# A change to a kernel

A Trainium2 kernel in raw Bass. Each change is traced through the code before it is run; then its result is given, and at the end why.

## The inputs

From the reference program:

~~~python
D_MODEL = 1024
BATCH = 1
SEQ = 128
DEPTH = 2
DEC_BATCH = 1
DEC_SEQ = 256
PAST_LEN = 128
GRID_W = 64
N_HEAD_A = 4
HD_A = 64
DV_A = 2 * HD_A
WIDTH_A = N_HEAD_A * DV_A
N_HEAD_B = 4
DK_B = 128
DV_B = 128
WIDTH_B = N_HEAD_B * DV_B
N_HEAD_C = 8
N_KV_C = 2
HD_C = 64
WIDTH_C = N_HEAD_C * HD_C
N_BRANCH = 3
D_FF = 2816
CHUNK = 64
Q_BLOCK = 128
ROPE_THETA = 10000.0
EPS = 1e-6
COL_SIZES = (
    N_HEAD_A * 2 * HD_A, N_HEAD_A * 2 * HD_A, WIDTH_A,
    N_HEAD_B * DK_B, WIDTH_B, N_HEAD_B * DK_B, N_HEAD_B * DK_B, WIDTH_B,
    WIDTH_C, N_KV_C * HD_C, N_KV_C * HD_C,
    N_BRANCH * D_MODEL,
)
COL_SPLITS = tuple(int(s) for s in np.cumsum(COL_SIZES)[:-1])
D_IN = int(sum(COL_SIZES))
kernel_name = 'hybrid_diffusion_prefix_trunk_step'
_drawn_inputs = setup_inputs
def setup_inputs(seed: int = 0) -> dict:
    key = jax.random.key(seed)
    ks = jax.random.split(key, 32)
    nrm = jax.random.normal
    f32 = jnp.float32
    d = D_MODEL
    return {
        'x_prompt': nrm(ks[0], (BATCH, SEQ, d), f32),
        'x_sample': nrm(ks[1], (DEC_BATCH, DEC_SEQ, d), f32),
        'c': nrm(ks[2], (DEC_BATCH, d), f32),
        'cache_a_k': nrm(ks[3], (DEC_BATCH, DEPTH, PAST_LEN, N_HEAD_A, 2 * HD_A), f32),
        'cache_a_v': nrm(ks[4], (DEC_BATCH, DEPTH, PAST_LEN, N_HEAD_A, DV_A), f32),
        'state_hgrn': nrm(ks[5], (DEC_BATCH, DEPTH, 2, N_HEAD_B, DK_B, DV_B), f32),
        'cache_c_k': nrm(ks[6], (DEC_BATCH, DEPTH, PAST_LEN, N_KV_C, HD_C), f32),
        'cache_c_v': nrm(ks[7], (DEC_BATCH, DEPTH, PAST_LEN, N_KV_C, HD_C), f32),
        'c_ctx': nrm(ks[8], (d,), f32),
        'ada_w': nrm(ks[9], (DEPTH, d, 9 * d), f32) * d ** -0.5,
        'ada_b': 0.02 * nrm(ks[10], (DEPTH, 9 * d), f32),
        'norm_pre': 1.0 + 0.05 * nrm(ks[11], (DEPTH, 3, d), f32),
        'norm_post': 1.0 + 0.05 * nrm(ks[12], (DEPTH, 3, d), f32),
        'ffn_gate': nrm(ks[13], (DEPTH, 2, d, D_FF), f32) * d ** -0.5,
        'ffn_up': nrm(ks[14], (DEPTH, 2, d, D_FF), f32) * d ** -0.5,
        'ffn_down': nrm(ks[15], (DEPTH, 2, D_FF, d), f32) * D_FF ** -0.5,
        'w_in': nrm(ks[16], (DEPTH, d, D_IN), f32) * d ** -0.5,
        'diff_lambda': 0.1 * nrm(ks[17], (DEPTH, 4, HD_A), f32),
        'diff_subln': 1.0 + 0.05 * nrm(ks[18], (DEPTH, DV_A), f32),
        'hgrn_lb': 0.5 * nrm(ks[19], (2, DEPTH, N_HEAD_B * DK_B), f32),
        'hgrn_gnorm': 1.0 + 0.05 * nrm(ks[20], (DEPTH, DV_B), f32),
        'gqa_qnorm': 1.0 + 0.05 * nrm(ks[21], (DEPTH, HD_C), f32),
        'gqa_knorm': 1.0 + 0.05 * nrm(ks[22], (DEPTH, HD_C), f32),
        'w_branch_a': nrm(ks[23], (DEPTH, WIDTH_A, d), f32) * WIDTH_A ** -0.5,
        'w_branch_b': nrm(ks[24], (DEPTH, WIDTH_B, d), f32) * WIDTH_B ** -0.5,
        'w_branch_c': nrm(ks[25], (DEPTH, WIDTH_C, d), f32) * WIDTH_C ** -0.5,
        'w_out': nrm(ks[26], (DEPTH, d, d), f32) * d ** -0.5,
    }
def setup_inputs(seed=0):
    import zlib
    import numpy as np
    out = dict(_drawn_inputs(seed))
    spreads = {}
    factors = {'state_hgrn': 8.0, 'gqa_qnorm': 8.0}
    for name, (base, spread) in spreads.items():
        noise = np.random.default_rng([zlib.crc32(name.encode()), seed]).standard_normal(out[name].shape)
        drawn = base * np.exp(spread * noise) if base else spread * noise
        out[name] = __import__('jax').numpy.asarray(drawn.astype(out[name].dtype))
    for name, factor in factors.items():
        out[name] = (out[name] * factor).astype(out[name].dtype)
    return out
~~~

## The kernel

This version passes the check below. Parts that the changes do not touch are left out, as marked.

~~~python
from collections import namedtuple
from contextlib import ExitStack
import math
import numpy as np
import concourse.bass as bass
from concourse import mybir
D, SEQ, LAT, DEPTH, PAST = 1024, 128, 256, 2, 128
T = SEQ + LAT
NB = T // 128
KT = D // 128
FF = 2816
FT = FF // 128
HA, HB, HC, KVC = 4, 4, 8, 2
# ... lines 14 to 27 left out
Unit = namedtuple("Unit", "kind nk width src dest k0 first last rhs tag n raw raw_turn split split_turn")
# ... lines 29 to 33 left out
    def next(self, key, count=1):
        self.n[key] = self.n.get(key, 0) + count
        return self.n[key]
    def value(self, key, back=0):
        return self.n.get(key, 0) - back
def build(nc, io, out):
    f32, f32r, u8 = mybir.dt.float32, mybir.dt.float32r, mybir.dt.uint8
    ALU, ACT, AX = mybir.AluOpType, mybir.ActivationFunctionType, mybir.AxisListType
    MUL, ADD, SUB = ALU.mult, ALU.add, ALU.subtract
    ds = bass.ds
    base = 16512
    def at(name, shape, dt, offset):
        size = (int(np.prod(shape[1:])) * (1 if dt == u8 else 4) + 31) // 32 * 32
        return nc.alloc_sbuf_tensor_at(name, shape, dt, offset=offset), offset + size
# ... lines 48 to 57 left out
    x_out, _ = at("x_out", [128, NB, D], f32, R)
    proj, r = at("proj", [128, P_TILES, T], f32, R)
    s_in, r = at("s_in", [128, 2, HB, 128], f32, r)
    s_mid, r = at("s_mid", [128, 2, HB, 128], f32, r)
# ... lines 62 to 94 left out
    x_rows, o = at("x_rows", [128, NB, D], f32, o)
# ... lines 96 to 103 left out
    v_nat, o = at("v_nat", [128, NB, 512], f32, o)
# ... lines 105 to 124 left out
    a_sq = in_proj("a_sq", AV, 4, f32)
    a_rt = in_proj("a_rt", AK, 4, f32)
    W0 = o = Y
    dec = []
    for b in range(2):
        t_, o = at(f"dec{b}", [128, 2 * T], f32, o)
        dec.append(t_)
    lev_k, lev_q = [], []
    for b in range(2):
        t_, o = at(f"lev_k{b}", [128, 2 * T], f32, o)
        lev_k.append(t_)
        lev_q.append(at(f"lev_q{b}", [128, 2 * T], f32, R + (CQ + 2 * b) * T * 4)[0])
    W1 = o
    scores, o = at("scores", [128, HB * T], f32, o)
    v_b, o = at("v_b", [128, NB, HB, 128], f32, o)
    b_f, o = at("b_f", [128, HB * T], f32, o)
    b_b, o = at("b_b", [128, HB * T], f32, o)
    assert o == Y_END
    k_sum, _ = at("k_sum", [128, HB * T], f32, W1)
    scan_b, _ = at("scan_b", [128, HB * T], f32, S_IN)
    q_st, o = at("q_st", [128, 2, HB, LAT], f32, W0)
    k_st, o = at("k_st", [128, HB, 256], f32, o)
    assert o == W1
    o_sq, o = at("o_sq", [128, HB, T], f32, W0)
    o_rt, o = at("o_rt", [128, HB, T], f32, o)
    assert o == W1
    k_bn, r = [], 0
    for b in range(2):
        t_, r = at(f"k_bn{b}", [128, HB, 2, 128], f32, R + (BFF + 4 * b) * T * 4)
        s_, r = at(f"s_out{b}", [128, HB, 128], f32, r)
        k_bn.append((t_, s_))
    o = Y_END
    con, o = at("con", [128, C_N], f32, o)
    masks, o = at("masks", [128, len(LEVELS), 128], u8, o)
    o = (o + 31) // 32 * 32
    reset, o = at("reset", [128, T], f32, o)
    vec, o = at("vec", [128, DEPTH, V_ROWS], f32, o)
    misc, o = at("misc", [128, M_ROWS], f32, o)
    mod, o = at("mod", [128, MOD_TILES, 2], f32, o)
    tick, o = at("tick", [128, 1], f32, o)
    tick_a, o = at("tick_a", [128, 1], f32, o)
    c_col, o = at("c_col", [128, KT, 32], f32, o)
    mA, o = at("mA", [128, KT, 2], f32, o)
    mB, o = at("mB", [128, KT, 2], f32, o)
    mG, o = at("mG", [128, KT, 2], f32, o)
    eps, o = at("eps", [128, 1], f32, o)
    lam_s, o = at("lam_s", [128, DEPTH, 2], f32, o)
    neg_lam, o = at("neg_lam", [128, DEPTH], f32, o)
    lb, o = at("lb", [128, DEPTH, 2, HB], f32, o)
    omlb, o = at("omlb", [128, DEPTH, 2, HB], f32, o)
    lb_d, o = at("lb_d", [128, 2, HB], f32, o)
    sub_g, o = at("sub_g", [128, DEPTH], f32, o)
    qn_g, o = at("qn_g", [128, DEPTH], f32, o)
    one_l, o = at("one_l", [128, 8], f32, o)
    lbl, o = at("lbl", [128, 2, 2, HB], f32, o)
    nmax, o = at("nmax", [128, 2, 2], f32, o)
# ... lines 181 to 186 stand in the diff
    head_ones, swap = con[:, C_HEAD:C_HEAD + 128], con[:, C_SWAP:C_SWAP + 128]
    with ExitStack() as ctx:
        def pb(name, shape):
            return ctx.enter_context(nc.psum_tensor(name, shape, f32))
        X = [pb("X0", [128, 2, 512]), pb("X1", [128, 2, 512])]
        Ab = pb("Ab", [128, 512])
        S5, S6, S7 = pb("S5", [128, 512]), pb("S6", [128, 512]), pb("S7", [128, 512])
        G = [Ab, S7, S5, S6]
        MOD = [Ab, S7, S6]
        def sem(name):
            return ctx.enter_context(nc.semaphore(name))
        loaded = [sem(f"loaded{s}") for s in range(RAW + HOLD)]
        hi_ready = [sem(f"hi_ready{s}") for s in range(SPLIT)]
        lo_ready = [sem(f"lo_ready{s}") for s in range(SPLIT)]
        first_in = [sem(f"first_in{n}") for n in range(16)]
        unit_done = [sem(f"unit_done{s}") for s in range(SPLIT)]
        x_free = [sem("x0_free"), sem("x1_free")]
        g_free = [sem(f"g{b}_free") for b in range(4)]
        names = ("const_in table_in mask_in rows_in lam_in_s lam_ready x_in xs_in rows_turned vec_ready c_ready c_zero x_turned x_copied x_ready "
                 "x_sq_ready y_sq_ready y_added sum_ready root_ready norm_ready hh_ready h_ready silu_ready act_ready "
                 "dve_step act_step half_done gate_ready gate_free sum_made mg_hi_ready ada_used ada_copied mod_taken "
                 "proj_ready ctx_in nat_ready nat_copied nat_out swap_ready rope_done scores_ready max_ready "
                 "probs_ready comb_ready turned_ready turned_copied out_ready out_taken "
                 "o_sq_ready o_sum_ready o_root_ready br_ready br_hi_ready split_ready "
                 "c_sq_ready c_sum_ready c_raw_ready c_root_ready a_ln_ready c_norm_done dup_ready dup_copied "
                 "rec_gate_ready f_ready logf_ready diag_in lev_free dec_ready exp_ready lev_ready lev_prod lev_taken "
                 "st_in st_exp q_dec_ready k_dec_ready kn_ready kn_copied st_ready st_taken o_ready o_taken bg_ready "
                 "sig_ready acc_ready mg_ready y_turned y_out_ready rows_out_ready stored_a stored_c stored_s stored_y s_in_s ctx_c_in v_ready c_keys_ready").split()
        S = {n: sem(n) for n in names}
        block = ctx.enter_context(nc.Block())
        ITEMS = [(l, half) for l in range(len(LEVELS)) for half in range(2)]
        STEPS = [(h, b) for h in range(4) for b in range(NB)]
        def keys_of(b):
            return [0] if b == 0 else [3, 1, 2]
        def weight(w, L, r0, nk, col, width, f=None):
            v = w[ds(L, 1), r0:r0 + nk * 128, ds(col, width)] if f is None else \
                w[ds(L, 1), f, r0:r0 + nk * 128, ds(col, width)]
            return v.rearrange("l (k p) c -> p (l k) c", p=128)
        def halves(L, w, col, dest, rhs, tag, tiles=KT, f=None):
            return [Unit("w", min(4, tiles - k0), 256, weight(io[w], L, k0 * 128, min(4, tiles - k0), col, 256, f), dest, k0,
                         k0 == 0, k0 + 4 >= tiles, rhs, tag, 0, 0, 0, 0, 0) for k0 in range(0, tiles, 4)]
        def ada(L, m0, m1):
            return [Unit("ada", 1, 1024, weight(io["ada_w"], L, k * 128, 1, m * 1024, 1024), 0, k, k == 0, k == KT - 1, "c", m,
                         0, 0, 0, 0, 0) for m in range(m0, m1) for k in range(KT)]
        def tile(L, col, tag):
            return Unit("w", KT, 128, weight(io["w_in"], L, 0, KT, col, 128), 0, 0, True, True, "h", tag, 0, 0, 0, 0, 0)
        def branch(L, b, i):
            return Unit("w", 4, 256, weight(io[f"w_branch_{'abc'[b]}"], L, 0, 4, i * 256, 256), 0, 0, True, True, ("br", b),
                        (f"y{'abc'[b]}", i), 0, 0, 0, 0, 0)
        def between(units, riders, first=0, rest=0):
            out_, n, r = units[:first], len(units) - first - rest, len(riders)
            for j, u in enumerate(units[first:]):
                out_.append(u)
                out_ += riders[j * r // n:(j + 1) * r // n]
            return out_
        def paired(units):
# ... lines 243 to 274 left out
        for L in range(DEPTH):
# ... lines 276 to 314 left out
        for name, units in PHASES.items():
            if name[1][:3] != "gap":
                continue
# ... lines 318 to 334 left out
        for name, j in ALL:
            u = PHASES[name][j]
            if u.kind == "ada":
                if name not in READERS:
                    late.append((SPLIT, name, j))
                continue
# ... lines 341 to 370 left out
                        return place[:, n, :]
                    n -= size
            return raw[:, u.raw, 0:u.nk * u.width]
        def slot(t, u):
            return t[:, u.split, 0:u.nk * u.width]
        @block.sync
        def _(sp):
            seen = Seen()
            def stream(n0, n1):
                for u in ALL[n0:n1]:
                    if u.raw >= RAW:
                        reader = READERS[u.raw_turn][u.raw - RAW]
                        sp.wait_ge(unit_done[reader.split], reader.split_turn + 1)
                    elif u.raw_turn:
                        before = RING[u.raw_turn * RAW + u.raw - RAW]
                        if before.kind == "w":
                            sp.wait_ge(lo_ready[before.split], before.split_turn + 1)
                        else:
                            sp.wait_ge(S["ada_used"], before.n + 1)
                    sp.dma_start(raw_of(u).rearrange("p (k c) -> p k c", c=u.width), u.src).then_inc(loaded[u.raw], 16)
            sp.dma_start(con[:, 0:C_DUP], io["consts"][:, 0:C_DUP]).then_inc(S["const_in"], 16)
            sp.dma_start(rows[0:V_ROWS, 0:DEPTH, :], io["vec_rows"].rearrange("l r c -> r l c")).then_inc(S["rows_in"], 16)
            for name, r0, n, c0, w in (("c_ctx", M_CTX, KT, 0, 128), ("c", M_C, KT, 0, 128), ("hgrn_lb", M_LB, 16, 0, 128),
                                       ("diff_subln", M_SUB, 2, 0, 128), ("hgrn_gnorm", M_GN, 2, 0, 128),
                                       ("gqa_qnorm", M_QN, 2, 0, 64), ("gqa_qnorm", M_QN, 2, 64, 64),
                                       ("gqa_knorm", M_KN, 2, 0, 64), ("gqa_knorm", M_KN, 2, 64, 64)):
                sp.dma_start(rows[r0:r0 + n, 2, c0:c0 + w], io[name]).then_inc(S["rows_in"], 16)
            sp.dma_start(x_rows[:, 0, :], io["x_prompt"][0]).then_inc(S["x_in"], 16)
            sp.dma_start(x_rows[:, 1:3, :], io["x_sample"][0].rearrange("(b p) c -> p b c", p=128)).then_inc(S["xs_in"], 16)
            for n, u in enumerate(PHASES["first"]):
                if n == 12:
                    stream(0, 2)
                sp.dma_start(raw_of(u).rearrange("p (k c) -> p k c", c=u.width), u.src).then_inc(first_in[u.n], 16)
            stream(2, RAW)
            sp.dma_start(con[:, C_DUP:], io["consts"][:, C_DUP:]).then_inc(S["table_in"], 16)
            sp.dma_start(lam_in[:, :, :, :], io["diff_lambda"].partition_broadcast(128)).then_inc(S["lam_in_s"], 16)
            sp.dma_start(mask_f[:, :, :], io["masks"]).then_inc(S["mask_in"], 16)
            stream(RAW, len(ALL))
            for n, (dst, b) in enumerate(((out["y_prompt"], 0), (out["y_sample"][128:256], 2))):
                sp.wait_ge(S["rows_out_ready"], n + 1)
                sp.dma_start(dst[:, 512:], x_out[:, b, 512:]).then_inc(S["stored_y"], 16)
        @block.gpsimd
        def _(pool):
            seen = Seen()
            def lows(upto):
                for u in W[seen.value("low"):min(upto, len(W))]:
                    seen.next("low")
                    pool.wait_ge(hi_ready[u.split], u.split_turn + 1)
                    half = u.nk * u.width // 2
                    for part in (slice(0, half), slice(half, 2 * half)):
                        ins = nc.gpsimd.tensor_tensor(slot(w_lo, u)[:, part], raw_of(u)[:, part], slot(w_hi, u)[:, part], SUB)
                    ins.then_inc(lo_ready[u.split], 1)
            def fill(count):
                for u in PHASES[L, "fill"][seen.next("fill", count) - count - 58 * L:][:count]:
                    lows(u.n + SPLIT + 1)
            def rec_decays():
# ... lines 427 to 444 stand in the diff
            for L in range(DEPTH):
                for f in range(2):
                    lows(END[L, f"down{f}"] + SPLIT)
                    if f == 0:
                        lows(END[L, "proj"] + SPLIT)
                        fill(30 + PRELUDE)
                        rec_decays()
                        lows(END[L, "out"] + SPLIT)
                        seen.start("fill", 58 * L + 58)
        @block.tensor
        def _(pe):
            seen = Seen()
            seen.start("act_ready", 1)
            def rows_of(rhs, k):
                if rhs == "mg":
                    return mg[k][0][:, k % 4, :], mg[k][1][:, k % 4, :]
                hi, lo = {"h": (h_hi, h_lo), "act": (act_hi, act_lo)}[rhs] if rhs in ("h", "act") else br[rhs[1]]
                return hi[:, k, :], lo[:, k, :]
            def product(dst, u, m, k0, start, stop, ks=None):
                hi, lo = (slot(t, u).rearrange("p (k c) -> p k c", c=u.width) for t in (w_hi, w_lo))
                for k in ks or range(u.nk):
                    r_hi, r_lo = rows_of(u.rhs, k0 + k)
                    for j, (w, r_) in enumerate(((hi, r_hi), (hi, r_lo), (lo, r_hi))):
                        mm = nc.tensor.matmul(dst, w[:, k, m * 128:m * 128 + 128], r_, start=start and k + j == 0,
                                              stop=stop and k == u.nk - 1 and j == 2)
                return mm
            def gemm(u):
                pe.wait_ge(lo_ready[u.split], u.split_turn + 1)
                for m in range(u.width // 128):
                    g = u.dest + m
                    if TURN[g]:
                        pe.wait_ge(g_free[BANK[g]], TURN[g])
                    mm = product(G[BANK[g]][:, 0:T], u, m, 0, True, True)
                    if m == 0 and u.width == 256:
                        mm.then_inc(S["half_done"], 1)
                mm.then_inc(unit_done[u.split], 1)
            def fill(count):
                for u in PHASES[L, "fill"][seen.next("fill", count) - count - 58 * L:][:count]:
                    if u.tag in (("ya", 0), ("yc", 0)):
                        pe.wait_ge(S["split_ready"], 3 * L + 1 + (u.tag[0] == "yc"))
                    gemm(u)
            def evicted(tag, m):
                for g in (TILE_OF[L, tag, m] - 1, TILE_OF[L, tag, m]):
                    pe.wait_ge(g_free[BANK[g]], TURN[g] + 1)
            def ada_unit(u):
                if u.raw < 0:
                    pe.wait_ge(first_in[u.n], 16)
                else:
                    pe.wait_ge(loaded[u.raw], 16 * (u.raw_turn + 1))
                g = u.n // KT
                if u.first and g >= 3:
                    pe.wait_ge(S["ada_copied"], g - 2)
                w = raw_of(u).rearrange("p (t q c) -> p q t c", q=4, c=32)
                for q in range(4):
                    mm = nc.tensor.matmul(MOD[g % 3][32 * q:32 * q + 32, 0:256].rearrange("p (t c) -> p t c", c=32),
                                          c_col[:, u.k0, :], w[:, q, :, :], start=u.first, stop=u.last, tile_position=(0, 32 * q))
# ... lines 501 to 503 left out
            def stream(units, moving=None):
# ... lines 505 to 511 left out
                for u in units:
                    if u.kind == "ada":
                        ada_unit(u)
                        continue
# ... lines 516 to 593 left out
            def attention(kind):
# ... lines 595 to 611 left out
                def turn(n):
                    h, b = STEPS[n]
                    pe.wait_ge(S["comb_ready"], seen.next("comb_ready"))
                    for c in range(1 if kind == "a" else 2):
                        for kb in range(len(keys_of(b))):
                            src = comb[:, kb * 128:kb * 128 + 128] if kind == "a" else \
                                p[n % 2][:, c, kb * 128:kb * 128 + 128]
                            mm = nc.tensor.transpose(X[n % 2][:, c, kb * 128:kb * 128 + 128], src, ident)
# ... lines 620 to 654 left out
            def recurrence():
# ... lines 656 to 660 left out
                pe.wait_ge(S["diag_in"], seen.next("diag_in"))
                q = proj[:, BQ:BQ + HB, :].rearrange("p h t -> p (h t)")
                for n in range(HB * NB):
# ... lines 664 to 667 left out
                for n in range(len(ITEMS)):
                    pe.wait_ge(S["lev_ready"], seen.next("lev_ready", 2))
# ... lines 670 to 680 left out
                for d in range(2):
# ... lines 682 to 690 left out
                    for j in range(2):
                        for h in range(HB):
# ... lines 693 to 699 left out
                for n in range(HB * NB):
                    h, b = n // NB, n % NB
# ... lines 702 to 711 left out
            def mixer():
# ... lines 713 to 737 left out
                for b in range(NB):
# ... lines 739 to 771 left out
            for b in range(NB):
# ... lines 773 to 800 left out
            for c in range(4):
                pe.wait_ge(S["x_ready"], KT + 3 * KT * DEPTH - KT + 2 * c + 2)
                for b in range(NB):
# ... lines 804 to 809 left out
        def _(act):
            seen = Seen()
            A = nc.scalar.activation
# ... lines 813 to 855 left out
            def inverse_root(parts, scale, dst, src):
                for out_, sums in parts:
                    ins = A(out_, sums, ACT.Ln, bias=eps[:, 0:1], scale=scale)
                ins.then_inc(S["act_step"], 1)
                act.wait_ge(S["act_step"], seen.next("act_step"))
                return A(dst, src, ACT.Exp, scale=-0.5)
            def root_of_sums():
                act.wait_ge(S["sum_ready"], seen.next("sum_ready"))
                A(root[:, :], S5[:, 0:T], ACT.Sqrt, bias=eps[:, 0:1], scale=1.0 / D).then_inc(S["root_ready"], 1)
# ... lines 865 to 879 left out
            def h_highs(k0, k1):
                for k in range(k0, k1):
                    act.wait_ge(S["norm_ready"], seen.next("norm_ready"))
                    for g, (t0, t1) in enumerate(((0, SEQ), (SEQ, T))):
                        ins = A(h_hi[:, k, t0:t1], sq[:, k, t0:t1], ACT.Identity, bias=mB[:, k, g:g + 1])
                    ins.then_inc(S["hh_ready"], 1)
# ... lines 886 to 912 left out
            def gates_of_b(n):
                if n in (0, 3):
                    z, bd = ((BFF, b_f), (BFB, b_b))[n // 3]
# ... lines 916 to 918 left out
                    A(zz, zz, ACT.Sigmoid, scale=-1.0).then_inc(S["rec_gate_ready"], 1)
                if n in (4, 6):
                    bd = (b_f, b_b)[n // 5]
# ... lines 922 to 927 left out
            def attention(kind):
                def exps(n):
                    w = SEQ if STEPS[n][1] == 0 else PAST + LAT
                    act.wait_ge(S["max_ready"], seen.next("max_ready"))
                    for c in range(2):
                        e = A(p[n % 2][:, c, 0:w], X[n % 2][:, c, 0:w], ACT.Exp, bias=nmax[:, n % 2, c:c + 1],
                              accum_out=esum[:, n % 2, c:c + 1])
                    e.then_inc(S["probs_ready"], 1)
                def copy(n):
                    w = SEQ if STEPS[n][1] == 0 else PAST + LAT
                    act.wait_ge(S["turned_ready"], seen.next("turned_ready"))
                    if n >= 1:
                        act.wait_ge(S["out_ready"], seen.next("out_ready"))
                    cs = 1 if kind == "a" else 2
                    A(pT[:, 0:cs, 0:w], X[n % 2][:, 0:cs, 0:w], ACT.Copy).then_inc(S["turned_copied"], 1)
                exps(0)
                exps(1)
                for n in range(len(STEPS)):
                    copy(n)
                    fill(1)
                    if kind == "c":
                        gates_of_b(n)
                    else:
                        norm_of_c(n)
                    if n + 2 < len(STEPS):
                        exps(n + 2)
                seen.next("out_ready")
            def mixer_loads(L):
                act.dma_start(ctx_k[:, :], io["cache_a_k"][ds(L, 1)].rearrange("l t c -> t (l c)")).then_inc(S["ctx_in"], 16)
                act.dma_start(ctx_v[:, :], io["cache_a_v"][ds(L, 1)].rearrange("l t c -> t (l c)")).then_inc(S["ctx_in"], 16)
            def mixer(L):
                act.wait_ge(S["nat_copied"], seen.next("nat_copied", 2))
                act.dma_start(out["new_a_v"][ds(L, 1)].rearrange("l t c -> t (l c)"), v_nat[:, 0, :]).then_inc(S["stored_a"], 16)
                act.dma_start(out["new_a_k"][ds(L, 1)].rearrange("l t c -> t (l c)"), k_nat[:, :]).then_inc(S["stored_a"], 16)
                seen.next("nat_copied")
                fill(2)
                attention("a")
                act.wait_ge(S["out_taken"], seen.next("out_taken", len(STEPS)))
                A(a_sq[:, :, :], proj[:, AQ:AQ + 4, :], ACT.Square).then_inc(S["o_sq_ready"], 1)
                fill(1)
                act.wait_ge(S["o_sum_ready"], seen.next("o_sum_ready"))
                A(a_rt[:, 0, :], X[1][:, 1, 0:T], ACT.Ln, bias=eps[:, 0:1], scale=1.0 / 128)
                A(a_rt[:, 1, :], S6[:, 0:T], ACT.Ln, bias=eps[:, 0:1], scale=1.0 / 128).then_inc(S["a_ln_ready"], 1)
                fill(1)
                act.wait_ge(S["o_sum_ready"], seen.next("o_sum_ready"))
                A(a_rt[:, 2, :], X[1][:, 1, 0:T], ACT.Ln, bias=eps[:, 0:1], scale=1.0 / 128)
                A(a_rt[:, 3, :], S6[:, 0:T], ACT.Ln, bias=eps[:, 0:1], scale=1.0 / 128).then_inc(S["a_ln_ready"], 1)
                act.wait_ge(S["a_ln_ready"], 2 * L + 2)
                A(a_rt[:, :, :], a_rt[:, :, :], ACT.Exp, scale=-0.5).then_inc(S["o_root_ready"], 1)
                fill(1)
                act.wait_ge(S["dup_ready"], seen.next("dup_ready"))
                A(c_kd[:, :, :], X[1][:, :, :], ACT.Copy).then_inc(S["dup_copied"], 1)
                fill(1)
                act.wait_ge(S["br_ready"], seen.next("br_ready"))
                A(br[0][0][:, :, :], proj[:, AQ:AQ + 4, :], ACT.Copy).then_inc(S["br_hi_ready"], 1)
                act.wait_ge(S["v_ready"], seen.next("v_ready"))
                act.dma_start(out["new_c_v"][ds(L, 1)].rearrange("l t c -> t (l c)"), c_nat[:, 0:128]).then_inc(S["stored_c"], 16)
                act.dma_start(out["new_c_k"][ds(L, 1)].rearrange("l t c -> t (l c)"), c_nat[:, 384:512]).then_inc(S["stored_c"], 16)
                fill(1)
                attention("c")
                seen.next("nat_copied")
                act.wait_ge(S["out_taken"], seen.next("out_taken", len(STEPS)))
                act.wait_ge(S["stored_c"], seen.next("stored_c", 32))
# ... lines 991 to 1004 stand in the diff
                bf4 = b_f[:, :].rearrange("p (h t) -> p h t", t=T)
                bb5 = b_b[:, :].rearrange("p (h b t) -> p h b t", h=HB, b=NB)
                A(q_st[:, 0, :, :], bf4[:, :, SEQ:T], ACT.Exp)
                A(q_st[:, 1, :, :], q_st[:, 1, :, :], ACT.Exp)
                for d in range(2):
                    A(dend[:, d, :], ends[:, d, 1 + d::NB], ACT.Exp)
                A(k_st[:, :, :], k_st[:, :, :], ACT.Exp).then_inc(S["exp_ready"], 1)
                fill(2)
                act.wait_ge(S["kn_ready"], seen.next("kn_ready"))
                A(k_st[:, :, :].rearrange("p h (b t) -> p h b t", b=2), bb5[:, :, 0:3:2, :], ACT.Exp) \
                    .then_inc(S["exp_ready"], 1)
                seen.next("kn_ready")
                for d in range(2):
                    fill(1)
                    act.wait_ge(S["st_taken"], seen.next("st_taken"))
                    act.dma_start(out["new_hgrn"][ds(L, 1), d].rearrange("l h k v -> k (l h) v"), k_bn[d][1][:, :, :]) \
                        .then_inc(S["stored_s"], 16)
                fill(1)
                act.wait_ge(S["o_taken"], seen.next("o_taken"))
                A(o_sq[:, :, :], proj[:, BQ:BQ + 4, :], ACT.Square).then_inc(S["o_sq_ready"], 1)
                fill(2)
                head_roots()
                act.wait_ge(S["br_ready"], seen.next("br_ready"))
                act.wait_ge(S["stored_s"], seen.next("stored_s", 32))
                A(br[1][0][:, :, :], proj[:, BQ:BQ + 4, :], ACT.Copy).then_inc(S["br_hi_ready"], 1)
                fill(3)
                for u in PHASES[L, "merge"]:
                    for m in (2 * u.tag[1], 2 * u.tag[1] + 1):
                        act.wait_ge(S["sum_made"], 8 * L + m + 1)
                        A(mg[m][0][:, m % 4, :], gate_b[:, m, :], ACT.Copy).then_inc(S["mg_hi_ready"], 1)
                    highs(u.n + SPLIT + 1)
            act.wait_ge(S["vec_ready"], 1)
            act.wait_ge(S["c_zero"], 1)
            A(c_col[:, :, 0:2].rearrange("p k g -> p g k"), misc[:, 0:16].rearrange("p (g k) -> p g k", g=2), ACT.Silu) \
                .then_inc(S["c_ready"], 1)
            A(lb[:, 1, :, :], lb_d[:, :, :], ACT.Sigmoid)
            A(omlb[:, 1, :, :], lb_d[:, :, :], ACT.Sigmoid, scale=-1.0)
            A(tick_a[:, :], eps[:, :], ACT.Sqrt)
            x_squares(0, KT)
            root_of_sums()
            highs(2)
            h_highs(0, 2)
            highs(SPLIT)
            h_highs(2, KT)
            silu_table()
            for L in range(DEPTH):
                stream(PHASES[L, "up0"], {"gate": gate_silu})
                if L == 0:
                    act.wait_ge(S["lam_ready"], 1)
                    A(lam_s[:, :, :], lam_s[:, :, :], ACT.Exp).then_inc(S["c_ready"], 1)
                root_table()
                stream(PHASES[L, "down0"], {"y": y_square})
                gap(PHASES[L, "gap0"])
                mixer_loads(L)
                stream(PHASES[L, "proj"], {})
# ... lines 1060 to 1071 left out
            for n in (0, 1, 2, 4):
                b, a = n % NB, n // NB
# ... lines 1074 to 1076 left out
                act.wait_ge(S["y_out_ready"], n + 1 if n < NB else NB + 1)
# ... lines 1078 to 1081 left out
        def _(dve):
# ... lines 1083 to 1087 left out
            def step(ins):
                ins.then_inc(S["dve_step"], 1)
# ... lines 1090 to 1100 left out
            def stream(units, outputs, early=None):
                for u in units:
                    if u.kind == "ada":
                        if u.last:
                            ada_take(u)
                        continue
# ... lines 1107 to 1153 left out
            def low_rows(b, t0):
                dve.wait_ge(S["br_hi_ready"], seen.next("br_hi_ready"))
                V.tensor_tensor(br[b][1][:, :, :], proj[:, t0:t0 + 4, :], br[b][0][:, :, :], SUB).then_inc(S["split_ready"], 1)
# ... lines 1157 to 1168 left out
            def marked(ins):
                ins.then_inc(S["dve_step"], 1)
                return seen.next("dve_step")
            GROUPS = list(enumerate(((0, SEQ), (SEQ, T))))
            def first_pre():
# ... lines 1174 to 1182 left out
                for k in range(KT):
                    for g, (t0, t1) in GROUPS:
                        ins = V.tensor_scalar(sq[:, k, t0:t1], sq[:, k, t0:t1], mA[:, k, g:g + 1], None, MUL)
                made = marked(ins)
# ... lines 1187 to 1193 left out
            def low(k):
                dve.wait_ge(S["hh_ready"], seen.next("hh_ready"))
                for g, (t0, t1) in GROUPS:
                    ins = V.scalar_tensor_tensor(h_lo[:, k, t0:t1], sq[:, k, t0:t1], mB[:, k, g:g + 1],
                                                 h_hi[:, k, t0:t1], ADD, SUB)
                ins.then_inc(S["h_ready"], 1)
            def pre():
                made = {}
                def times_scale(k):
                    for g, (t0, t1) in GROUPS:
                        ins = V.tensor_scalar(y[:, k, t0:t1], x[:, k, t0:t1], mA[:, k, g:g + 1], None, MUL)
                    made[k] = marked(ins)
# ... lines 1206 to 1247 left out
            def y_out():
                def go(u, i):
                    dve.wait_ge(S["y_sq_ready"], seen.next("y_sq_ready"))
                    for m in range(2):
                        for g, (t0, t1) in GROUPS:
                            ins = V.tensor_scalar(y[:, 2 * i + m, t0:t1], X[u.dest][:, m, t0:t1], mG[:, 2 * i + m, g:g + 1],
                                                  None, MUL)
                    ins.then_inc(x_free[u.dest], 1)
# ... lines 1256 to 1258 left out
                    elif i < 3:
# ... lines 1260 to 1311 left out
                        V.tensor_copy(proj[64:128, CQ + h, t], S6[64:128, 0:128]).then_inc(S["out_taken"], 1)
                maxima(0)
                maxima(1)
                weights(0)
                for n in range(len(STEPS)):
                    if n >= 1:
                        take(n - 1)
                    else:
                        dve.wait_ge(S["turned_ready"], seen.next("turned_ready", len(STEPS)) - len(STEPS) + 1)
                    if n + 1 < len(STEPS):
                        weights(n + 1)
                    fill(1)
                    if kind == "c":
                        gates_of_b(n)
                        if n == 3:
                            low_rows(0, AQ)
                    else:
                        norm_of_c(n)
                    if n + 2 < len(STEPS):
                        maxima(n + 2)
                take(len(STEPS) - 1)
            def flat(tile0):
                return proj[:, tile0:tile0 + 4, :].rearrange("p h t -> p (h t)")
            def norm_of_c(n):
                if 5 <= n < 10:
                    dve.wait_ge(S["c_sum_ready"], seen.next("c_sum_ready"))
                    V.tensor_copy(c_rt[:, n - 5, :], S6[:, 0:T]).then_inc(S["c_raw_ready"], 1)
                if n == 11:
                    dve.wait_ge(S["c_root_ready"], seen.next("c_root_ready"))
                    V.scalar_tensor_tensor(flat(CQ), flat(CQ), one_l[:, 3:4], c_rt[:, 0:4, :].rearrange("p h t -> p (h t)"),
                                           MUL, MUL)
                    V.scalar_tensor_tensor(proj[:, CK, :], proj[:, CK, :], one_l[:, 4:5], c_rt[:, 4, :], MUL, MUL) \
                        .then_inc(S["c_norm_done"], 1)
            def norm_heads(tile0, g, rt):
                dve.wait_ge(S["o_root_ready"], seen.next("o_root_ready"))
                return V.scalar_tensor_tensor(flat(tile0), flat(tile0), g, rt[:, :, :].rearrange("p h t -> p (h t)"),
                                              MUL, MUL)
            def gates_of_b(n):
                if n in (1, 2, 4, 5):
                    d = n // 3
                    z, bd = ((BFF, b_f), (BFB, b_b))[d]
                    if n in (1, 4):
                        dve.wait_ge(S["rec_gate_ready"], seen.next("rec_gate_ready"))
                    for h in (0, 1) if n in (1, 4) else (2, 3):
                        V.tensor_scalar(bd[:, h * T:h * T + T], bd[:, h * T:h * T + T], lbl[:, 1, d, h:h + 1],
                                        lbl[:, 0, d, h:h + 1], MUL, ADD)
                        ins = V.tensor_scalar(proj[:, z + h, :], proj[:, z + h, :], lbl[:, 1, d, h:h + 1], None, MUL)
                    step(ins)
                    if n in (2, 5):
                        V.tensor_scalar(bd[:, :], bd[:, :], 2.0 ** -64, None, ALU.max).then_inc(S["f_ready"], 1)
                if n in (6, 7, 8, 9):
                    src, dst = ((b_f, b_f), (b_b, scan_b))[n // 8]
                    if n in (6, 8):
                        dve.wait_ge(S["logf_ready"], seen.next("logf_ready"))
                    for h in (0, 1) if n in (6, 8) else (2, 3):
# ... lines 1367 to 1375 stand in the diff
                V.tensor_copy(v_b[:, 0:2, :, :].rearrange("p b h c -> p b (h c)"), X[0][:, :, :])
                V.tensor_copy(v_b[:, 2, :, :].rearrange("p h c -> p (h c)"), X[1][:, 0, :]).then_inc(S["nat_copied"], 1)
                dve.wait_ge(S["stored_c"], 32 * L + 32)
                dve.wait_ge(S["bg_ready"], seen.next("bg_ready"))
                V.tensor_tensor(k_sum[:, :], flat(BFF), flat(BFB), ADD).then_inc(S["diag_in"], 1)
                fill(PRELUDE - 1)
                low_rows(2, CQ)
                dve.wait_ge(S["lev_prod"], seen.next("lev_prod"))
                blocks = scores[:, :].rearrange("p (n c) -> p n c", c=128)
                V.tensor_tensor(blocks[:, 0:8, :], X[0][:, :, :].rearrange("p a (b c) -> p (a b) c", c=128),
                                wide(ident, 8), MUL)
                step(V.tensor_tensor(blocks[:, 8:12, :], X[1][:, 0, :].rearrange("p (b c) -> p b c", c=128),
                                     wide(ident, 4), MUL))
                dve.sem_inc(S["lev_taken"], 1)
                def products(n):
                    l, half = ITEMS[n]
                    par, b = LEVELS[l], LEVELS[l] // 2
                    for d in range(2):
                        e, to_k, to_q, q, k = (t.rearrange("p (n c) -> p n c", c=par) for t in (
                            dec[d][:, :], lev_k[n % 2][:, :], lev_q[n % 2][:, :], flat(BQ)[:, half * 768:half * 768 + 768],
                            flat((BFF, BFB)[d])[:, half * 768:half * 768 + 768]))
                        ks, qs = (slice(0, b), slice(b, par)) if d == 0 else (slice(b, par), slice(0, b))
                        dve.wait_ge(S["exp_ready"], seen.next("exp_ready"))
                        V.tensor_tensor(to_k[:, :, ks], e[:, :, ks], k[:, :, ks], MUL)
                        V.tensor_tensor(to_q[:, :, qs], e[:, :, qs], q[:, :, qs], MUL).then_inc(S["lev_ready"], 1)
                def pick(n):
                    l, half = ITEMS[n]
                    dve.wait_ge(S["lev_taken"], seen.next("my_lev"))
                    dve.wait_ge(S["lev_prod"], seen.next("lev_prod"))
                    V.memset(tick[:, :], 0.0)
                    V.copy_predicated(blocks[:, half * 6:half * 6 + 6, :].rearrange("p (a j) c -> p a j c", a=2),
                                      masks[:, l, :].unsqueeze(1).unsqueeze(1).broadcast_to([128, 2, 3, 128]),
                                      X[n % 2][:, :, 0:384].rearrange("p a (j c) -> p a j c", j=3)) \
                        .then_inc(S["lev_taken"], 1)
                for n in range(len(ITEMS) + 1):
                    if n < len(ITEMS):
                        products(n)
                    if n >= 1:
                        pick(n - 1)
                        fill(LEVEL_FILL[n - 1])
                dve.wait_ge(S["lev_taken"], seen.next("my_lev"))
                e4 = ends[:, :, :].rearrange("p d (h b) -> p d h b", b=NB)
                bb4 = b_b[:, :].rearrange("p (h b t) -> p h b t", h=HB, b=NB)
                bf4 = b_f[:, :].rearrange("p (h b t) -> p h b t", h=HB, b=NB)
                qs4 = q_st[:, 1, :, :].rearrange("p h (b t) -> p h b t", b=2)
                ks4 = k_st[:, :, :].rearrange("p h (b t) -> p h b t", b=2)
                for h in range(HB):
                    V.tensor_tensor(qs4[:, h], e4[:, 1, h, 1:3].unsqueeze(2).broadcast_to([128, 2, 128]), bb4[:, h, 1:3, :], SUB)
                    ins = V.tensor_tensor(ks4[:, h], e4[:, 0, h, 0:2].unsqueeze(2).broadcast_to([128, 2, 128]), bf4[:, h, 0:2, :], SUB)
                ins.then_inc(S["st_exp"], 1)
                fill(2)
                dve.wait_ge(S["exp_ready"], seen.next("exp_ready"))
                q3 = proj[:, BQ:BQ + 4, SEQ:T]
                V.tensor_tensor(k_st[:, :, :], k_st[:, :, :], proj[:, BFF:BFF + 4, 0:256], MUL).then_inc(S["k_dec_ready"], 1)
                for d in range(2):
                    ins = V.tensor_tensor(q_st[:, d, :, :], q_st[:, d, :, :], q3, MUL)
                ins.then_inc(S["q_dec_ready"], 1)
                fill(1)
                for d in range(2):
# ... lines 1435 to 1437 left out
                    if d == 0:
                        dve.wait_ge(S["exp_ready"], seen.next("exp_ready"))
                        pb4 = proj[:, BFB:BFB + 4, :].rearrange("p h (b t) -> p h b t", b=NB)
                        for h in range(HB):
                            ins = V.tensor_tensor(ks4[:, h], ks4[:, h], pb4[:, h, 0:3:2, :], MUL)
                        ins.then_inc(S["k_dec_ready"], 1)
# ... lines 1444 to 1446 left out
                    for h in range(HB):
# ... lines 1448 to 1456 left out
            def layer_factors(L):
                for j, src in enumerate((neg_lam[:, ds(L, 1)], sub_g[:, ds(L, 1)], misc[:, ds(L + M_GN, 1)],
                                         qn_g[:, ds(L, 1)], misc[:, ds(L + M_KN, 1)])):
                    V.tensor_scalar(one_l[:, j:j + 1], src, 1.0, None, MUL)
                V.tensor_scalar(lbl[:, 0, :, :], lb[:, ds(L, 1)].rearrange("p l d h -> p (l d) h"), 1.0, None, MUL)
                step(V.tensor_scalar(lbl[:, 1, :, :], omlb[:, ds(L, 1)].rearrange("p l d h -> p (l d) h"), 1.0, None, MUL))
            def mixer(L):
# ... lines 1464 to 1486 left out
                for g in range(KVC):
# ... lines 1488 to 1492 left out
                    ins = V.tensor_copy(c_vd[:, g, 3, :, :], wide(ctx_cv[:, g * 64:g * 64 + 64], 2))
                ins.then_inc(S["v_ready"], 1)
# ... lines 1495 to 1517 left out
            for b in range(NB):
# ... lines 1519 to 1572 left out
            for n in (3, 5):
                b = n % NB
# ... lines 1575 to 1604 left out
INS = {"x_prompt": None, "x_sample": None, "c": (KT, 128), "c_ctx": (KT, 128),
       "cache_a_k": (DEPTH, PAST, 512), "cache_a_v": (DEPTH, PAST, 512), "state_hgrn": (DEPTH, 2, HB, 128, 128),
# ... lines 1607 to 1610 left out
OUTS = {"y_prompt": (SEQ, D), "y_sample": (LAT, D), "new_a_k": (DEPTH, SEQ, 512), "new_a_v": (DEPTH, SEQ, 512),
        "new_hgrn": (DEPTH, 2, HB, 128, 128), "new_c_k": (DEPTH, SEQ, 128), "new_c_v": (DEPTH, SEQ, 128)}
SHAPES = [(1, SEQ, D), (1, LAT, D), (1, DEPTH, SEQ, HA, 128), (1, DEPTH, SEQ, HA, 128),
          (1, DEPTH, 2, HB, 128, 128), (1, DEPTH, SEQ, KVC, 64), (1, DEPTH, SEQ, KVC, 64)]
# ... lines 1615 to 1631 left out
~~~

## The check

Each version is built for the chip and then run in the instruction-level simulator with its race detector on. The run must end, and the outputs must be finite and agree with the reference within bounds. A version can fail by a data race, a semaphore race, a deadlock, NaN or inf, wrong values, a read of memory that it has not written, or a refusal by the build. The simulator fills memory that was never written with NaN and refuses most reads of bytes that still belong to an earlier tile.

## Change 1, to the kernel above

~~~diff
--- before.py
+++ after.py
@@ -181,6 +181,7 @@
     esum, o = at("esum", [128, 2, 2], f32, o)
     rsum, o = at("rsum", [128, 2], f32, o)
     ends, o = at("ends", [128, 2, HB * NB], f32, o)
+    neg_mid, o = at("neg_mid", [128, 2, HB * NB], f32, o)
     dend, o = at("dend", [128, 2, HB], f32, o)
     assert o <= nc.sbuf_usable_end, (o, nc.sbuf_usable_end)
     ident, ones = con[:, C_ID:C_ID + 128], con[:, C_ONE:C_ONE + 128]
@@ -427,18 +428,16 @@
                 pool.wait_ge(S["diag_in"], seen.next("diag_in"))
                 for n, (l, half) in enumerate(ITEMS):
                     par, b = LEVELS[l], LEVELS[l] // 2
-                    for d in range(2):
+                    for d in range(2 if l else 0):
                         src = (b_f, b_b)[d][:, half * 768:half * 768 + 768].rearrange("p (n c) -> p n c", c=par)
                         dst = dec[d][:, :].rearrange("p (n c) -> p n c", c=par)
                         mid = src[:, :, b - 1:b] if d == 0 else src[:, :, b:b + 1]
                         mid = mid.broadcast_to([128, 768 // par, b])
-                        if n:
-                            pool.wait_ge(S["lev_ready"], seen.next("lev_ready"))
+                        pool.wait_ge(S["lev_ready"], 28 * L + 2 * n - 1 + d)
                         nc.gpsimd.tensor_tensor(dst[:, :, 0:b], mid, src[:, :, 0:b], SUB)
                         nc.gpsimd.tensor_tensor(dst[:, :, b:], src[:, :, b:], mid, SUB).then_inc(S["dec_ready"], 1)
                     if n:
                         fill(LEVEL_FILL[n - 1])
-                seen.next("lev_ready", 2)
             lows(2)
             pool.wait_ge(S["h_ready"], 3)
             lows(SPLIT)
@@ -991,14 +990,26 @@
                 act.wait_ge(S["nat_ready"], 5 * L + 5)
                 A(br[2][0][:, :, :], proj[:, CQ:CQ + 4, :], ACT.Copy).then_inc(S["br_hi_ready"], 1)
                 fill(PRELUDE)
-                def decays():
+                def decays(n):
+                    if n == 0:
+                        act.wait_ge(S["diag_in"], seen.next("diag_in"))
                     for d in range(2):
+                        if n == 1:
+                            act.wait_ge(S["lev_ready"], 28 * L + 1 + d)
+                        if n < 2:
+                            for j in range(6):
+                                t0 = (6 * n + j) * 128
+                                src, to = (b_f, b_b)[d][:, t0:t0 + 128], dec[d][:, j * 128:j * 128 + 128]
+                                A(to[:, 0:64], src[:, 0:64], ACT.Exp, bias=(b_f, b_b)[d][:, t0 + 63 + d:t0 + 64 + d], scale=-1.0)
+                                ins = A(to[:, 64:], src[:, 64:], ACT.Exp, bias=neg_mid[:, d, 6 * n + j:6 * n + j + 1])
+                            ins.then_inc(S["exp_ready"], 1)
+                            continue
                         act.wait_ge(S["dec_ready"], seen.next("dec_ready"))
                         A(dec[d][:, :], dec[d][:, :], ACT.Exp).then_inc(S["exp_ready"], 1)
-                decays()
+                decays(0)
                 for n in range(len(ITEMS)):
                     if n + 1 < len(ITEMS):
-                        decays()
+                        decays(n + 1)
                     fill(LEVEL_FILL[n])
                 fill(1)
                 act.wait_ge(S["st_exp"], seen.next("st_exp"))
@@ -1367,9 +1378,11 @@
                         ins = V.tensor_tensor_scan(dst[:, h * T:h * T + T], reset[:, :], src[:, h * T:h * T + T], 0.0, MUL, ADD)
                     step(ins)
                 if n == 10:
+                    V.tensor_scalar(neg_mid[:, 0, :], b_f[:, 63::128], -1.0, None, MUL)
                     V.tensor_copy(ends[:, 0, :], b_f[:, 127::128])
                     V.tensor_copy(ends[:, 1, :], scan_b[:, 127::128])
                     step(V.tensor_tensor(b_b[:, :], scan_b[:, :], b_b[:, :], SUB))
+                    V.tensor_scalar(neg_mid[:, 1, :], b_b[:, 64::128], -1.0, None, MUL)
             def recurrence():
                 dve.wait_ge(S["nat_ready"], seen.next("nat_ready"))
                 fill(1)
~~~

### Trace

1. Hunks in order.
 - Allocation: `neg_mid` [128, 2, 12] f32 between `ends` and `dend`, 96 bytes per partition.
 - Pool `rec_decays`: level 0 (items 0 and 1) no longer writes `dec`; the counted `lev_ready` waits become the explicit value `28 * L + 2 * n - 1 + d`, and the trailing `seen.next("lev_ready", 2)` goes.
 - ScalarE: `decays(n)` waits on `diag_in` at n=0 and on `lev_ready` at n=1, and writes Exp straight from `b_f`/`b_b` into `dec` for n<2.
 - VectorE: `gates_of_b(10)` writes the two halves of `neg_mid`.

2. Space. 2·12·4 = 96 bytes, a multiple of 32, so later offsets keep their alignment. The total rests on left-out offsets and cannot be formed. `neg_mid` overlays nothing, since it lies on the running `o` chain after `Y_END`.

3. Indices of `neg_mid`. `b_f` is [128, 1536], and `b_f[:, 63::128]` gives 63, 191, ..., 1471, which is 12 columns. `b_b[:, 64::128]` gives 64, ..., 1472, also 12. Both match HB·NB = 12. Column 6n+j is the block starting at `t0 = (6 * n + j) * 128`; for n=1, j=5, t0 = 1408 and the column is 11, in bounds.

4. Is the arithmetic the old one? The old pool code with par=128, b=64 wrote `mid - src[0:64]` and `src[64:] - mid`, with mid at 63 for d=0 and at 64 for d=1, followed by Exp. The new first half uses `scale=-1.0` and bias at `t0 + 63 + d`, so 63 or 64. The second half uses bias `neg_mid[:, d, ...]`, the negation of those same columns. The Trainium skill's ScalarE page states that scale and bias are one fused multiply-add with a single rounding, so scaling by ±1 rounds as the subtraction did. Destinations j·128 for j=0..5 cover 768 = `2 * T` columns, all of each `dec[d]`. Values are the same provided `LEVELS[0]` is 128. That line is left out; the constant 28 agrees with 14 items of two increments, seven levels.

5. Does VectorE read settled bytes when forming `neg_mid`? The d=0 half reads `b_f`, whose scans at n=6 and n=7 each end in `step(ins)`. The d=1 half reads `b_b` right after `step(V.tensor_tensor(b_b..., SUB))`. The visible body of `step` starts with `ins.then_inc(S["dve_step"], 1)`; the rest is left out. The old code depends on it in the same position, with n=8's rewritten `bd` among its readers, and `marked` is the separate form that returns a value without waiting. A wait inside `step` is therefore the reading that fits, and it covers the new read. n=10 is reached, because `attention("c")` runs n=0..11 and calls `gates_of_b(n)` each trip.

6. Can ScalarE read `neg_mid` before it is written? The second half carries no increment of its own. Later on the same queue comes `V.tensor_tensor(k_sum...).then_inc(S["diag_in"], 1)`, and ScalarE waits `seen.next("diag_in")`, so L+1, ahead of its first new activation. VectorE is a strict FIFO, and the skill's DRAIN account has each operation follow the flush of the previous; the stale-read warning concerns a dependent read with no semaphore, whereas here there is one. Several unrelated VectorE operations also separate the write from the increment. The same chain delivers `b_f` and `b_b`.

7. Does ScalarE touch `dec` too early at n=0? The pool's former first write was released by `diag_in` alone, and ScalarE now takes that same release. VectorE's earlier accesses to the Y region precede that increment in its queue. For L=1, the `q_st` and `o_sq` overlays at W0 from L=0 were finished a layer earlier. Pool work still in flight at this point reads `raw`, `w_hi` and `w_lo`, none of which is `dec` by name; the placement lines are left out.

8. Reuse of `dec` at n=1. ScalarE waits `28 * L + 1 + d`. Each `products(n)` increments `lev_ready` once per d, on `to_q`, after both reads of `dec[d]`. For L=0, value 1 means products(0), d=0 is done; value 2 means d=1. For L=1 the values are 29 and 30. The overwritten buffer has been consumed.

9. Pool at n=2: the value is 28L+3, then 28L+4. Those increments are products(1), d=0 and d=1, which waited on `exp_ready` from ScalarE's n=1 writes. The pool's overwrite is thus ordered behind ScalarE's write and VectorE's read. At n=13: 28L+25 and 28L+26, products(12). The old counter gave 2(n−1)+d+1 = 2n−1+d, the same numbers, and the removed final `next(2)` only rounded 26 up to 28 per layer, which `28 * L` now supplies.

10. Counts. `dec_ready` falls from 28 to 24 increments per layer; ScalarE waits on it only for n=2..13, also 24, through its own counter, so L=1 starts at 25 on both sides. `exp_ready` still rises once per (n, d): the inner loop keeps the last `ins`, increments, then `continue`. VectorE's 28 waits match, and the two later `exp_ready` increments keep their places. Each of these semaphores still has one incrementing engine, so no wait can be met by a different producer.

11. Could the new wait close a cycle? `diag_in` needs `bg_ready`, `stored_c` and `nat_ready`, all of which the pool path already needed before ScalarE could pass its first `dec_ready`. ScalarE has already issued `br_hi_ready` for branch c, so VectorE's `low_rows(2, CQ)` passes. Run: ScalarE n=0 gives `exp_ready`; VectorE products(0) gives `lev_ready`; ScalarE n=1; `fill(LEVEL_FILL[0])`. The pool skips n=0, and at n=1 goes straight to `fill(LEVEL_FILL[0])`, which needs `hi_ready` from a ScalarE fill standing before decays(2). Then the pool waits for 28L+3, which comes from products(1), already released. decays(2) follows. An earlier pool fill is still gated by `hi_ready`. No cycle forms.

12. Operand rules. The biases are [128, 1] f32 SBUF slices, the activation outputs are [128, 64] SBUF, and the VectorE additions have one strided SBUF input. `neg_mid` is rewritten in L=1 only after VectorE has waited on L=0's `exp_ready`, so ScalarE's old reads are behind it.

13. Weighing. No hunk leaves an unordered access, an unmatched count or a changed value. The riskiest new access is ScalarE's read of `neg_mid[:, 1, :]`, whose write has no increment of its own; the later `.then_inc(S["diag_in"], 1)` with `act.wait_ge(S["diag_in"], ...)` closes it. What remains open is the left-out space total and `LEVELS[0]`. The version is expected to pass.

Verdict before the run: it passes the check (chance of passing: 89 in 100).

### Result

The version passed the check. It also gave the right result on a Trainium2 chip.

## Why change 1 passed

A near version failed with a data race:

~~~text
RaceCondition: Single-core race (core 0)
WRITE(dec0_142) without proper synchronization with prior op WRITE(dec0_142) which is Activation instruction #347, but this WRITE is only synchronized with Activation instructions through #346.
Prior Instruction I-16798 : ACT Activation wait:S[dec_ready]>=1 out=[dt.float32@dec0_142_set:[[768, 128], [1, 768]]] in=[dt.float32@dec0_142_set:[[768, 128], [1, 768]], 0, 1, 0] func=ActivationFunctionType.Exp  update:S[exp_ready]++1
[cut]
~~~

From that version to this one:

~~~diff
--- before.py
+++ after.py
@@ -429,18 +429,14 @@
                 for n, (l, half) in enumerate(ITEMS):
                     par, b = LEVELS[l], LEVELS[l] // 2
-                    for d in range(2) if l else ():
+                    for d in range(2 if l else 0):
                         src = (b_f, b_b)[d][:, half * 768:half * 768 + 768].rearrange("p (n c) -> p n c", c=par)
                         dst = dec[d][:, :].rearrange("p (n c) -> p n c", c=par)
                         mid = src[:, :, b - 1:b] if d == 0 else src[:, :, b:b + 1]
                         mid = mid.broadcast_to([128, 768 // par, b])
-                        if n == 2:
-                            pool.wait_ge(S["lev_ready"], 28 * L + 3 + d)
-                        elif n > 2:
-                            pool.wait_ge(S["lev_ready"], seen.next("lev_ready"))
+                        pool.wait_ge(S["lev_ready"], 28 * L + 2 * n - 1 + d)
                         nc.gpsimd.tensor_tensor(dst[:, :, 0:b], mid, src[:, :, 0:b], SUB)
                         nc.gpsimd.tensor_tensor(dst[:, :, b:], src[:, :, b:], mid, SUB).then_inc(S["dec_ready"], 1)
                     if n:
                         fill(LEVEL_FILL[n - 1])
-                seen.next("lev_ready", 4)
             lows(2)
             pool.wait_ge(S["h_ready"], 3)
~~~

The place most easily broken is the reuse of `dec` by the Pool, since level 0 no longer goes through it. What holds is `pool.wait_ge(S["lev_ready"], 28 * L + 2 * n - 1 + d)`. VectorE raises `lev_ready` only after reading `dec[d]`, which it does only after ScalarE's `exp_ready`. At n=3, d=0, L=0 the value is 5, reached when products(2) has read `dec[0]`, so after ScalarE's in-place Exp of item 2.

The near version used explicit values at n=2 (3 and 4), but from n=3 `seen.next("lev_ready")`, a counter that neither the skipped item 1 nor the explicit waits at n=2 advanced. It gave 1 and 2 where 5 and 6 are needed, already met by then. The message's prior op, the Exp on `dec0` with `wait:S[dec_ready]>=1`, is ScalarE's Exp of item 2, the first `dec_ready` wait. The unordered WRITE is likely the Pool's at n=3, d=0; the visible message does not name its engine. In layer 1 the counter would start at 27 instead of 33 (not run).

The rule comes from code and message: the wait that a buffer's reuse rests on must carry a value that is reached only when the previous user of that buffer is done. ScalarE's new first writes are covered by its `diag_in` and `28 * L + 1 + d` waits.

The trace in hindsight. The forecast was right. Step 9 decided it: 2n−1+d equals the old counter, giving 3 and 4 at n=2 and 25 and 26 at n=13 in layer 0. Steps 8 and 10 recount correctly (29 and 30; 24 `dec_ready` increments, layer 1 from 25).

Step 5 is false in "n=8's rewritten `bd`": at n=8 and 9 the scan reads `b_b` and writes `scan_b`; printed VectorE lines rewrite `bd` at n=1, 2, 4 and 5, and the scans at n=6 and 7 rewrite `b_f`. Step 7 is false in counting `w_lo` among what the Pool reads: the printed `lows` writes `w_lo` and reads `raw` and `w_hi`.

Step 5's wait inside `step`, step 4's `LEVELS[0]` of 128, step 2's space and step 11's ScalarE `fill` rested on left-out lines. The pass settles the space doubt and, for this run, the values, ordering and absence of deadlock.

To carry over. When some loop items move to another engine, recompute every remaining semaphore threshold from the producer's count for that item, because a per-wait counter falls behind by the waits that no longer advance it where the producer still increments for them. Check the first trip after any special case, and the start of the next layer.
